# A change to a kernel

A Trainium2 kernel in raw Bass. Each change is traced through the code before it is run; then its result is given, and at the end why.

## The inputs

From the reference program:

~~~python
D_MODEL = 2048
BATCH = 1
SEQ = 256
DEPTH = 1
CONV_CH = 1024
CONV_K = 31
N_HEADS = 8
QK_NOPE = 128
QK_ROPE = 64
V_HEAD = 128
QK_HEAD = QK_NOPE + QK_ROPE
Q_LORA = 768
KV_LORA = 512
ATTN_CH = N_HEADS * V_HEAD
MIX_WIDTH = CONV_CH + ATTN_CH
IN_COLS = 2 * CONV_CH + Q_LORA + KV_LORA + QK_ROPE
ROPE_THETA = 10000.0
Q_BLOCK = 128
D_FF = ((8 * D_MODEL // 3 + 255) // 256) * 256
EPS = 1e-6
HEAD_DIM = 128
N_GDN_HEADS = 8
N_MOBA_HEADS = 8
GDN_WIDTH = N_GDN_HEADS * HEAD_DIM
MOBA_WIDTH = N_MOBA_HEADS * HEAD_DIM
MIX_WIDTH_2 = GDN_WIDTH + MOBA_WIDTH
IN_PROJ_WIDTH = 4 * GDN_WIDTH + 2 * N_GDN_HEADS + 3 * MOBA_WIDTH
GDN_CONV = 4
GDN_CHUNK = 64
MOBA_BLOCK = 256
MOBA_TOPK = 3
MOBA_Q_CHUNK = 64
REL_BUCKETS = 32
REL_MAX_DIST = 128
MEM_LEN = 256
N_XATTN_HEADS = 4
XATTN_WIDTH = N_XATTN_HEADS * HEAD_DIM
D_FF_2 = 5632
FFN_CONV = 3
NEG = -1e30
_drawn_inputs = setup_inputs
def setup_inputs(seed=0):
    out = dict(first_inputs(seed))
    for name, value in second_inputs(seed + 1).items():
        if name != "x":
            out[name + "_2"] = value
    return out
def setup_inputs(seed=0):
    import zlib
    import numpy as np
    out = dict(_drawn_inputs(seed))
    spreads = {}
    factors = {'conv_ln_b': 3.629,
     'mix_norm_g_2': 4.787,
     'gdn_norm_g_2': 8.0,
     'moba_norm_g_2': 23.018,
     'xattn_norm_g_2': 8.0,
     'mem_norm_g_2': 8.0,
     'ffn_norm_g_2': 6.32,
     'ffn_conv_b_2': 22.25,
     'final_norm_g_2': 8.026}
    for name, (base, spread) in spreads.items():
        noise = np.random.default_rng([zlib.crc32(name.encode()), seed]).standard_normal(out[name].shape)
        drawn = base * np.exp(spread * noise) if base else spread * noise
        out[name] = __import__('jax').numpy.asarray(drawn.astype(out[name].dtype))
    for name, factor in factors.items():
        out[name] = (out[name] * factor).astype(out[name].dtype)
    return out
~~~

## The kernel

This version passes the check below. Parts that the changes do not touch are left out, as marked.

~~~python
import math
from contextlib import ExitStack
import numpy as np
import concourse.bass as bass
from concourse import mybir
F32 = mybir.dt.float32
F32R = mybir.dt.float32r
I32 = mybir.dt.int32
ACT = mybir.ActivationFunctionType
ALU = mybir.AluOpType
AX = mybir.AxisListType
P = 128
T = 256
# ... lines 14 to 33 left out
KB = 1024
COLUMNS = {}
_at = 0
for _name, _n in [("pre_mix", 16), ("q_norm", 6), ("kv_norm", 4), ("conv_b", 8), ("conv_ln_g", 8),
                  ("conv_ln_b", 8), ("conv_out", 8), ("attn_out", 8), ("post_mix", 16), ("pre_ffn", 16),
                  ("post_ffn", 16), ("mix2", 16), ("gdn_norm", 1), ("moba_norm", 1), ("xattn", 16),
                  ("mem", 16), ("ffn2", 16), ("ffn_conv_b", 44), ("final", 16), ("conv_w", 8 * CONV_K),
# ... lines 41 to 45 left out
def constants():
    c = {}
    c["ident"] = np.eye(P, dtype=np.float32)
# ... lines 49 to 59 left out
    c["rope_m"] = np.stack([rot, dup, dup @ rot], 1)
# ... lines 61 to 81 left out
class Milestones:
    def __init__(self, sem, names):
        self.sem, self.names, self.n = sem, names, 0
    def reach(self, ins, name):
        assert self.names[self.n] == name, (self.names[self.n], name)
        self.n += 1
        ins.then_inc(self.sem, 1)
    def wait(self, eng, name):
        eng.wait_ge(self.sem, self.names.index(name) + 1)
class Chain:
    def __init__(self, sem):
        self.sem, self.n = sem, 0
    def step(self, ins):
        self.n += 1
        ins.then_inc(self.sem, 1)
    def sync(self, eng):
        eng.wait_ge(self.sem, self.n)
    def link(self, eng, ins):
        self.step(ins)
        self.sync(eng)
def build(nc, A, out):
    with ExitStack() as ctx:
        def sem(name):
            return ctx.enter_context(nc.semaphore(name))
        base = (nc.sbuf_base + 31) // 32 * 32
        def sb(name, shape, dt=F32, at=None):
            return nc.alloc_sbuf_tensor_at(name, shape, dt, offset=at)
        top = [base]
        def room(nbytes):
            a = top[0]
            top[0] += (nbytes + 31) // 32 * 32
            assert top[0] <= nc.sbuf_usable_end, (top[0], nc.sbuf_usable_end)
            return a
        xt = sb("xt", [P, DC, T], F32, room(16 * KB))
        a_x2 = room(32 * KB)
        x2 = sb("x2", [P, DC, 2, T], F32R, a_x2)
        tx = sb("tx", [P, 32, T], F32, a_x2)
        a_raw = room(RAW * 8 * KB)
        w_raw = sb("w_raw", [P, RAW, KC, W], F32, a_raw)
        w_lo = sb("w_lo", [P, RAW, KC, W], F32R, a_raw)
        w_hi = sb("w_hi", [P, HIS, HALF, W], F32R, room(HIS * 4 * KB))
        a_ar = room(88 * KB)
        h2 = sb("h2", [P, FC, 2, T], F32R, a_ar)
        ar = sb("ar", [P, 88, T], F32, a_ar)
        cols = sb("cols", [P, NCOL], F32, room(4 * NCOL))
        ident = sb("ident_s", [P, P], F32, room(4 * P))
        ones = sb("ones", [P, P], F32, room(4 * P))
        a_half = room(4 * KB)
        half = sb("half", [P, 4, T], F32, a_half)
        a_gate, a_up = room(4 * KB), room(4 * KB)
        gate = sb("gate", [P, 4, T], F32, a_gate)
        up = sb("up", [P, 4, T], F32, a_up)
        rs_x = sb("rs_x", [P, T], F32, room(KB))
        a_ssq = room(4 * KB)
        ssq = sb("ssq", [P, 4, T], F32, a_ssq)
        st_y = sb("st_y", [P, T], F32, room(KB))
        st_v = sb("st_v", [P, T], F32, room(KB))
        small = sb("small", [P, 2, 64], F32, room(512))
        rs_col = sb("rs_col", [P, 3, TT], F32, room(32))
        def col(name, k=0, n=1, rows=P):
            b, size = COLUMNS[name]
            return cols[0:rows, b + k:b + k + n]
        ps = ctx.enter_context(nc.psum_tensor("ps", [P, 8, W], F32))
        M1 = 0
# ... lines 146 to 154 stand in the diff
        RQK, RBETA, RG = 85, 86, 87
        AT, QK, UU, BB0, TM, VB, OG = 57, 65, 73, 81, 24, 16, 16
        GC, L2SQ, MOSQ = 57, 65, 33
        BI0, BI1, O2B = 57, 24, 77
        bias2_lo = sb("bias2_lo", [P, 5, 384], F32, a_ar + BI0 * KB)
        bias2_hi = sb("bias2_hi", [P, 3, 384], F32, a_ar + BI1 * KB)
        wide_tmp = sb("wide_tmp", [P, 8, T], F32, a_gate)
        XK, XVN, XQ = 0, 8, 12
        XP_AT, XT_AT = 36, 44
        XM = 20
        rel_hot = sb("rel_hot", [BUCKETS, 384], F32, a_gate)
        rel_neg = sb("rel_neg", [H, 384], F32, a_gate + 2 * KB)
        rel_b = sb("rel_b", [BUCKETS, H], F32, a_up)
        rel_e = sb("rel_e", [H, 384], F32, a_up + KB)
        xq1 = sb("xq1", [P, 6, 2, T], F32R, a_ar + 64 * KB)
        xm2 = sb("xm2", [P, DC, 2, T], F32R, a_ar + 24 * KB)
        masks = sb("masks_s", [P, 8, P], F32, a_ssq)
        nk = sb("nk", [P, 2, 2 * H], F32, room(128))
        rel_d = nc.dram_tensor("rel_d", [H, 384], F32, kind="Internal").ap()
        rel_s = nc.dram_tensor("rel_s", [H, P, 384], F32, kind="Internal").ap()
        def w_cols(w, at, width):
            v = w.rearrange("(c p) n -> p c n", p=P)
            return lambda i, k0, kn: [(slice(0, kn), slice(0, width), v[:, k0:k0 + kn, at:at + width])]
        def w_loop(w, at, step=W):
            v = w.rearrange("(c p) n -> p c n", p=P)
            return lambda i, k0, kn: [(slice(0, kn), slice(0, W), v[:, k0:k0 + kn, bass.ds(i * step + at, W)])]
        def w_heads(w, per, h0, n, off, width):
            v = w.rearrange("(c p) (h d) -> p c h d", p=P, d=per)
            return lambda i, k0, kn: [
                (k, slice(0, n * width), v[:, k0 + k, h0:h0 + n, off:off + width]) for k in range(kn)]
        def w_twice(w, at, shift):
            v = w.rearrange("(c p) n -> p c n", p=P)
            return lambda i, k0, kn: [(slice(0, kn), slice(b, b + n), v[:, k0:k0 + kn, at:at + n])
                                      for b, n in ((0, shift), (shift, P - shift))]
        FULL = [0, 128, 256, 384]
        def group(src, tiles, kc=KC, at=FULL, out=None, kind="z", parts=1, p0=0, banks=None):
            return dict(src=src, tiles=tiles, kc=kc, at=at, out=out, kind=kind, parts=parts, p0=p0, banks=banks)
# ... lines 192 to 268 left out
                g.per_unit += [len(gr["at"])] * (2 * gr["tiles"])
# ... lines 270 to 325 left out
        def load(sp, g):
            def body(i):
                for j in range(g.tiles):
                    gr, jj = group_of(g, j)
                    sp.wait_ge(products, used(g, i, 2 * j, 2 * slot_lag(g, i, j) - 1))
                    if g.name == "conv_in" and j == 0:
                        for k0, done in ((0, w_first), (HALF, w_loaded[slot(g, 0)])):
                            for ks, cs, src in gr["src"](i, k0, HALF):
                                sp.dma_start(w_raw[:, slot(g, 0), k0:k0 + HALF, cs], src).then_inc(done, 16)
                        continue
                    for ks, cs, src in gr["src"](i, jj * gr["kc"], gr["kc"]):
                        sp.dma_start(w_raw[:, slot(g, j), ks, cs], src).then_inc(w_loaded[slot(g, j)], 16)
# ... lines 338 to 341 left out
        def unit(g, u):
            gr, _ = group_of(g, u // 2)
            return gr, u // 2, slice(HALF * (u % 2), HALF if u % 2 == 0 else gr["kc"]), slice(0, gr["at"][-1] + P)
        def split_act(act, g, i, u):
            _, j, ks, cs = unit(g, u)
# ... lines 347 to 351 left out
            nc.scalar.activation(w_hi[:, u % HIS, 0:ks.stop - ks.start, cs], w_raw[:, slot(g, j), ks, cs], ACT.Copy)\
                .then_inc(hi_done, 1)
        def split_dve(dve, g, i, u):
            _, j, ks, cs = unit(g, u)
            dve.wait_ge(hi_done, g.u0 + u + 1 + i * g.units)
            nc.vector.tensor_tensor(w_lo[:, slot(g, j), ks, cs], w_raw[:, slot(g, j), ks, cs],
                                    w_hi[:, u % HIS, 0:ks.stop - ks.start, cs].bitcast(F32), ALU.subtract)\
                .then_inc(lo_done, 1)
        def pair(gr, b):
            M = len(gr["at"])
            if M == 1:
                return 0, 1, slice(b * P, (b + 1) * P), ps[:, gr["banks"]:gr["banks"] + 1, :]
            n = min(2, M - 2 * b)
            if gr["form"] == "narrow":
                return 2 * b, n, slice(0, T), ps[:, gr["banks"] + b, 0:n * T].rearrange("p (c t) -> p c t", c=n)
            first = gr["banks"] + 2 * b
            return 2 * b, n, slice(0, T), ps[:, first:first + n, :]
# ... lines 369 to 373 left out
        def evict_act(act, g, i, gr):
            e = g.e0 + gr["e"] + i * g.ops
            M = len(gr["at"])
# ... lines 377 to 389 left out
            if g.name in STREAM_STAT:
# ... lines 391 to 397 left out
                where, base_c, step = gr["out"]
                y, sq = chunk(where, base_c, step, i, M), sq_buf[gr["n"] % 2]
                if isinstance(q, int) and q == parts - 1:
                    act.wait_ge(evicted, e + 1)
                    nc.scalar.activation(sq[:, 0:2, :], y[:, 0:2, :], ACT.Square).then_inc(sq_half, 1)
                    act.wait_ge(evicted, e + 2)
                    nc.scalar.activation(sq[:, 2:4, :], y[:, 2:4, :], ACT.Square).then_inc(squares, 1)
                else:
                    act.wait_ge(evicted, e + 2)
                    nc.scalar.activation(sq[:], y, ACT.Square).then_inc(squares, 1)
# ... lines 408 to 430 left out
        def mix_evict(act, g, i, gr):
# ... lines 432 to 438 left out
            for b in range(2):
                c, n, _, bank = pair(gr, b)
                group_ready(act, g, i, gr, b)
                ins = nc.scalar.activation(sq_buf[q % 2][:, c:c + n, :], bank, ACT.Square)
# ... lines 443 to 446 left out
                for m in range(c, c + n):
                    nc.scalar.activation(where[:, base_c + m, :], bank[:, m - c, :], ACT.Copy,
                                         scale=col("post_mix", 4 * q + m)).then_inc(geared, 1)
        def evict_dve(dve, g, i, gr):
# ... lines 451 to 457 left out
            M = len(gr["at"])
            f = g.f0 + i
            kind = gr["kind"]
            if kind == "v":
                where, base_c, step = gr["out"]
                dve.wait_ge(col_in, 16 * (g.column + 1))
                for t in range(TT):
                    group_ready(dve, g, i, gr, t)
                    c = base_c + t * step
# ... lines 467 to 469 left out
            if gr["form"] == "narrow" and kind == "add":
                _, base_c, step = gr["out"]
                for b in range(2):
                    c, n, _, bank = pair(gr, b)
                    x = chunk(xt, base_c + c, step, i, n)
                    group_ready(dve, g, i, gr, b)
                    nc.vector.tensor_tensor(x, x, bank, ALU.add).then_inc(evicted, 1)
                return
            if gr["form"] == "narrow":
                assert kind == "z"
                where, base_c, step = gr["out"]
                for b in range(2):
                    c, n, h, bank = pair(gr, b)
                    group_ready(dve, g, i, gr, b)
                    nc.vector.tensor_tensor(chunk(where, base_c + c, step, i, n)[:, :, h], bank[:, :, h],
# ... lines 485 to 487 left out
            if kind == "add":
                _, base_c, step = gr["out"]
                a0 = g.a0 + gr["e"] + i * g.ops
                def add_low(b):
                    c, n, _, banks = pair(gr, b)
                    x = chunk(xt, base_c + c, step, i, n)
                    dve.wait_ge(half_out, h0 + b + 1)
                    nc.vector.tensor_tensor(x, x, banks[:, :, T:2 * T], ALU.add).then_inc(add_half, 1)
                def add_high(b):
                    c, n, _, _ = pair(gr, b)
                    x = chunk(xt, base_c + c, step, i, n)
# ... lines 499 to 518 left out
            else:
                where, base_c, step = gr["out"]
                dst = lambda c, n: chunk(where, base_c + c, step, i, n)
                whole = chunk(where, base_c, step, i, M)
# ... lines 523 to 590 left out
        def chunk(where, first, step, i, n=None):
            if isinstance(i, int):
                c = first + i * step
                return where[:, c, :] if n is None else where[:, c:c + n, :]
            c = bass.ds(i * step + first, n or 1)
            return where[:, c, :].rearrange("p a n -> p (a n)") if n is None else where[:, c, :]
        def bc(v, n):
            return (v if isinstance(v, bass.AP) else v[:]).unsqueeze(1).to_broadcast([P, n, T]) if n > 1 else (v if isinstance(v, bass.AP) else v[:]).unsqueeze(1)
# ... lines 599 to 639 left out
        def multiply(pe, g, *stats, between=None, filler=None, at=FIRST + 1):
            def body(i, first=0, last=g.units):
                for u in range(first, last):
                    if filler and u:
                        next(filler, None)
                    gr, j, ks, _ = unit(g, u)
# ... lines 646 to 648 left out
                    pe.wait_ge(*g.needs(gr["p0"] + jj * gr["kc"] + ks.stop))
# ... lines 650 to 656 left out
                    w_h = lambda k, c: w_hi[:, u % HIS, k - ks.start, c]
                    w_l = lambda k, c: w_lo[:, slot(g, j), k, c]
                    x = lambda k: g.x(gr["p0"] + jj * gr["kc"] + k)
                    first = n == 0 and not (g.name == "w_out" and gr["p0"])
                    if gr["form"] == "swap":
                        for t in range(TT):
                            bank = ps[:, gr["banks"] + t, :]
                            tok = slice(t * P, (t + 1) * P)
                            for k in range(ks.start, ks.stop):
                                nc.tensor.matmul(bank, x(k)[:, 0, tok], w_h(k, slice(0, W)),
                                                 start=(n == 0 and k == 0), stop=False)
                                nc.tensor.matmul(bank, x(k)[:, 1, tok], w_h(k, slice(0, W)), start=False, stop=False)
                                nc.tensor.matmul(bank, x(k)[:, 0, tok], w_l(k, slice(0, W)), start=False,
                                                 stop=(final and k == ks.stop - 1)).then_inc(products, 1)
                        continue
                    for m, c0 in enumerate(gr["at"]):
                        cs = slice(c0, c0 + P)
                        if n == 0 and stats and u > FIRST and first_turn(i) and gr["banks"] + m == SUM_BANK[stats[-1]]:
                            pe.wait_ge(st_var, roots_before(stats[-1]) + 1)
                        if gr["form"] == "wide":
                            bank = ps[:, gr["banks"] + m, :]
                            for k in range(ks.start, ks.stop):
                                nc.tensor.matmul(bank, w_h(k, cs), x(k).rearrange("p a n -> p (a n)"),
                                                 start=(n == 0 and k == 0), stop=False)
                            for k in range(ks.start, ks.stop):
                                ins = nc.tensor.matmul(bank[:, T:2 * T], w_l(k, cs), x(k)[:, 0, :],
                                                       start=False, stop=(final and k == ks.stop - 1))
                        else:
                            out_m = ps[:, gr["banks"] + m // 2, m % 2 * T:(m % 2 + 1) * T]
                            last_m = m % 2 == 1 or m == len(gr["at"]) - 1
                            for k in range(ks.start, ks.stop):
# ... lines 688 to 690 left out
                                ins = nc.tensor.matmul(out_m, w_l(k, cs), x(k)[:, 0, :], start=False,
                                                       stop=(final and k == ks.stop - 1 and last_m))
# ... lines 693 to 794 left out
        def prep_dve(dve, name, src, gain, square=None, c0=0, count=None):
            off, n, first = PREPS[name]
            x2 = PREP_TO.get(name, x2_)
            for c in range(c0, c0 + (count or n)):
                dve.wait_ge(x_hi, off + c + 1)
                hi = x2[:, first + c, 0, :].bitcast(F32)
                if gain is None:
                    ins = nc.vector.tensor_tensor(x2[:, first + c, 1, :], src(c), hi, ALU.subtract)
                else:
                    ins = nc.vector.scalar_tensor_tensor(x2[:, first + c, 1, :], src(c), gain(c), hi,
# ... lines 805 to 808 left out
        def prep_steps_act(act, name, src, gain, ready, after=None, first=None):
# ... lines 810 to 917 left out
        def root_act(act, name, n):
# ... lines 919 to 925 left out
            act_chain.link(act, nc.scalar.activation(y, v, ACT.Ln))
# ... lines 927 to 946 left out
        def newton(dve, v, y, dst):
            dve_chain.link(dve, nc.vector.scalar_tensor_tensor(v, v, -0.5, y, ALU.mult, ALU.mult))
            dve_chain.link(dve, nc.vector.tensor_tensor(v, v, y, ALU.mult))
            return nc.vector.scalar_tensor_tensor(dst, v, 1.5, y, ALU.add, ALU.mult)
        act_chain = Chain(sem("act_chain"))
        dve_chain = Chain(sem("dve_chain"))
        def source(whole, first):
            f = lambda c: whole[:, first + c, :]
            f.whole, f.first = whole, first
            return f
        def gain_of(name):
            return lambda c: col(name, c)
        def banks_out(name):
            g = G[name]
            return lambda c: (evicted, g.e0 + c // 2 + 1)
        xs = source(xt, 0)
# ... lines 963 to 969 stand in the diff
        C3 = 2 * math.pi - C1 - C2
        def rope_tables_dve(dve):
# ... lines 972 to 978 stand in the diff
            rope.wait(dve, "ang")
            rope.reach(nc.vector.tensor_scalar(tmp_n, ang, 1 / (2 * math.pi), 12582912.0, ALU.mult, ALU.add), "t")
            rope.wait(dve, "t")
            rope.reach(nc.vector.tensor_scalar(tmp_n, tmp_n, -12582912.0, None, ALU.add), "n")
            rope.wait(dve, "n")
            yield
            for k, c in enumerate((C1, C2, C3)):
                rope.reach(nc.vector.scalar_tensor_tensor(tmp_r, tmp_n, -c, ang if k == 0 else tmp_r,
                                                          ALU.mult, ALU.add), f"r{k + 1}")
                rope.wait(dve, f"r{k + 1}")
            yield
            rope.reach(nc.vector.tensor_scalar(tmp_c, tmp_r, math.pi / 2, None, ALU.add), "c1")
            rope.wait(dve, "c1")
            rope.reach(nc.vector.tensor_scalar(tmp_n, tmp_c, math.pi, -2 * math.pi, ALU.is_gt, ALU.mult), "c2")
            rope.wait(dve, "c2")
            rope.reach(nc.vector.tensor_tensor(tmp_c, tmp_c, tmp_n, ALU.add), "c3")
            rope.wait(dve, "c3")
            dve_chain.link(dve, nc.vector.tensor_scalar(tmp_c, tmp_c, PI, -PI, ALU.min, ALU.max))
            rope.reach(nc.vector.tensor_scalar(tmp_r, tmp_r, PI, -PI, ALU.min, ALU.max), "s2")
            yield
        def rope_tables_act(act):
            yield from idle(13)
            rope.wait(act, "s2")
            act.wait_ge(dve_chain.sem, 2)
            rope_s.reach(nc.scalar.activation(ar[:, SIN, :], tmp_r, ACT.Sin), "sin")
            rope_s.reach(nc.scalar.activation(ar[:, COS, :], tmp_c, ACT.Sin), "cos")
            yield
        def rope_pe(pe):
            pe.wait_ge(evicted, G["w_out"].e0)
            for c in range(4):
                nc.tensor.matmul(ps[:, 4 + c, 0:T], rope_m[:, 0, :], ar[:, Q1 + 8 + c, :], start=True, stop=True)
            for k in range(2):
                last = nc.tensor.matmul(ps[:, 4 + k, T:2 * T], rope_m[:, 1 + k, :], ar[:, Z1 + 26, :],
                                        start=True, stop=True)
            rope_t.reach(last, "rot")
        def rope_dve(dve):
            rope_s.wait(dve, "cos")
            rope_t.wait(dve, "rot")
            q = ar[:, Q1 + 8:Q1 + 12, :]
# ... lines 1018 to 1027 stand in the diff
            act.wait_ge(group_out, g.g0 + 2 * k + 2)
            v = ar[:, Z1 + 8 + 4 * k:Z1 + 12 + 4 * k, :]
            nc.scalar.activation(v, v, ACT.Sigmoid).then_inc(u_sig, 1)
            yield
        def conv_steps(dve):
            for k in range(2):
                dve.wait_ge(u_sig, k + 1)
                nc.vector.tensor_tensor(ar[:, U1 + 4 * k:U1 + 4 * k + 4, :], ar[:, Z1 + 4 * k:Z1 + 4 * k + 4, :],
                                        ar[:, Z1 + 8 + 4 * k:Z1 + 12 + 4 * k, :], ALU.mult).then_inc(u_done, 1)
                dve.wait_ge(u_done, k + 1)
                yield
                mine = range(4 * k, min(4 * k + 4, CV))
                for s in range(CONV_K):
                    if s:
                        dve.wait_ge(tap1, 4 * k * CONV_K + len(mine) * s)
                    for c in mine:
                        y, u = ar[:, Z1 + c, :], ar[:, U1 + c, :]
                        w = col("conv_w", c * CONV_K + CONV_K - 1 - s)
                        if s == 0:
                            nc.vector.tensor_scalar(y, u, w, col("conv_b", c), ALU.mult, ALU.add).then_inc(tap1, 1)
# ... lines 1048 to 1053 left out
        diag_x2 = [sb(f"diag{k}", [P, DG, P], F32, a_x2 + at * KB) for k, at in enumerate((20, 0))]
        diag_ar = [sb(f"diag_tail{k}", [P, CONV_K - DG, P], F32, a_ar + 57 * KB + at) for k, at in enumerate((0, 3584))]
# ... lines 1056 to 1058 left out
        def diag_steps(act):
            act.wait_ge(products, AHEAD_P + G["uq"].p0)
            act.wait_ge(aux_loaded, 16 * N_AUX)
            for k, c in enumerate((CC - 1, CV)):
                for s in range(CONV_K):
                    nc.scalar.activation(diag(k, s), ident[:], ACT.Copy,
                                         scale=col("conv_w", c * CONV_K + CONV_K - 1 - s)).then_inc(diag_done, 1)
# ... lines 1066 to 1091 left out
        ATTN = {a.name: a for a in ATTN}
        scored, biased, maxed = sem("scored"), sem("biased"), sem("maxed")
        exped, p_normed, p_inv = sem("exped"), sem("p_normed"), sem("p_inv")
        p_turned, p_kept = sem("p_turned"), sem("p_kept")
        o_summed, o_kept = sem("o_summed"), sem("o_kept")
        def vn(a):
            n = a.heads
            return ar[:, a.vn:a.vn + n, :].rearrange("p c t -> p (c t)")\
                .rearrange("p (k h d) -> p k h d", k=TT, h=n)
        def attn_scores(pe, a, h):
            w0, w1 = a.widths
            n = a.first + h
            if n >= 2:
                pe.wait_ge(biased, n - 1)
            bank = ps[:, 4 + n % 2, :]
            for t, w, at in ((0, w0, 0), (1, w1, w0)):
# ... lines 1108 to 1116 stand in the diff
            n = a.first + h
            pe.wait_ge(p_normed, n + 1)
            if n >= 1:
                pe.wait_ge(p_kept, n)
            s = a.s_buf[:, 2 * (n % 2):2 * (n % 2) + 2, :].rearrange("p c t -> p (c t)")
            for t, at, w in ((0, 0, w0), (1, w0, w1)):
                for k in range(w // P):
                    last = nc.tensor.transpose(ps[:, 6, k * T + t * P:k * T + (t + 1) * P],
                                               s[:, at + k * P:at + (k + 1) * P], ident[:])
            last.then_inc(p_turned, 1)
        def attn_weigh(pe, a, h):
            w0, w1 = a.widths
            n = a.first + h
            pe.wait_ge(p_kept, n + 1)
            if n >= 1:
                pe.wait_ge(o_kept, n)
# ... lines 1133 to 1168 left out
        def attn_keep(act, a, h):
# ... lines 1170 to 1177 left out
            else:
                act_chain.step(nc.scalar.activation(pt[:, T + P:2 * T], ps[:, 6, T + P:2 * T], ACT.Copy))
# ... lines 1180 to 1191 left out
        def attn_bias(dve, a, h):
# ... lines 1193 to 1198 left out
            bank = ps[:, 4 + n % 2, 0:w0 + w1]
            if a.bias:
                ins = nc.vector.scalar_tensor_tensor(s, bank, a.scale, a.bias(h), ALU.mult, ALU.add)
            else:
                ins = nc.vector.tensor_scalar(s, bank, a.scale, None, ALU.mult)
# ... lines 1204 to 1206 left out
            for t, at, w in ((0, 0, w0), (1, w0, w1)):
                ins = nc.vector.tensor_reduce(m[:, t:t + 1], s[:, at:at + w], AX.X, ALU.max, negate=True)
                if t == 0:
                    dve_chain.step(ins)
            dve_chain.sync(dve)
            ins.then_inc(maxed, 1)
        def attn_norm(dve, a, h):
# ... lines 1214 to 1220 left out
            dve_chain.step(nc.vector.tensor_scalar(s[:, 0:w0], s[:, 0:w0], m[:, 8:9], None, ALU.mult))
            dve_chain.sync(dve)
# ... lines 1223 to 1240 left out
        def cross_pe(pe):
# ... lines 1242 to 1250 left out
            def turn(h):
# ... lines 1252 to 1254 left out
                for t in range(TT):
                    for k in range(TT):
                        last = nc.tensor.transpose(ps[:, 2 + h % 2, k * T + t * P:k * T + (t + 1) * P],
                                                   xp[:, 2 * h + t, k * P:(k + 1) * P], ident[:])
# ... lines 1259 to 1325 left out
        hn_sq, hn_rows, hn_root = sem("hn_sq"), sem("hn_rows"), sem("hn_root")
        hn_var = sem("hn_var")
        hn_done, hn_spread, hn_used = sem("hn_done"), sem("hn_spread"), sem("hn_used")
        SPREADS = {"l2": 0, "gdn": 8, "moba": 12}
        HN_AT = {"l2": 0, "gdn": 1, "moba": 2}
        HN_SQ = {"l2": 0, "gdn": 2, "moba": 3}
        def headnorm_squares(act, src, sq, r):
            nc.scalar.activation(sq(r), span(src, 8 * r, 8), ACT.Square).then_inc(hn_sq, 1)
        def headnorm_root(act, name):
            k = HN_AT[name]
            act.preload_act_table_set(LN_EXP)
            act.wait_ge(hn_var, k + 1)
            act_chain.link(act, nc.scalar.activation(st_y[0:48, :], st_v[0:48, :], ACT.Ln))
            nc.scalar.activation(st_y[0:48, :], st_y[0:48, :], ACT.Exp, scale=-0.5).then_inc(hn_root, 1)
        def headnorm_pe(pe, name, n, sq, rows):
            k, s0 = HN_AT[name], HN_SQ[name]
# ... lines 1342 to 1348 stand in the diff
                if h % 8 == 7:
                    yield
            p0 = SPREADS[name]
            pe.wait_ge(hn_done, k + 1)
            for hp in range(n // 2):
                if hp >= 4:
                    pe.wait_ge(hn_used, p0 + hp - 3)
                for hh in range(2):
                    last = spread(4 + hp % 4, hh, rows, 2 * hp + hh)
                last.then_inc(hn_spread, 1)
# ... lines 1359 to 1368 stand in the diff
            k = HN_AT[name]
            dve.wait_ge(hn_rows, k + 1)
            v, y = st_v[0:48, :], st_y[0:48, :]
            nc.vector.tensor_scalar(v, ps[0:48, 7, 0:T], scale, EPS, ALU.mult, ALU.add).then_inc(hn_var, 1)
            yield
            dve.wait_ge(hn_root, k + 1)
            dve_chain.link(dve, newton(dve, v, y, y))
            two_parts(dve, rows, y, st_y[32:48, :]).then_inc(hn_done, 1)
            yield
            p0 = SPREADS[name]
            for hp in range(n // 2):
                dve.wait_ge(hn_spread, p0 + hp + 1)
                v2 = span(src, 2 * hp, 2).rearrange("p c t -> p (c t)")
                if extra and hp < 4:
                    ins = nc.vector.scalar_tensor_tensor(v2, v2, extra, ps[:, 4 + hp % 4, :], ALU.mult, ALU.mult)
                else:
                    ins = nc.vector.tensor_tensor(v2, v2, ps[:, 4 + hp % 4, :], ALU.mult)
# ... lines 1386 to 1394 stand in the diff
            pool.dma_start(rel_neg[:], A["hot_neg"]).then_inc(rel_in, 16)
            pool.dma_start(rel_b[:], A["rel_bias_2"]).then_inc(rel_in, 16)
            pool.wait_ge(rel_sb, 1)
            pool.dma_start(rel_d, rel_e[:]).then_inc(rel_out, 16)
            pool.wait_ge(rel_out, 16)
            pool.dma_start(rel_s, rel_d.unsqueeze(1).to_broadcast([H, P, 384])).then_inc(rel_out, 16)
            pool.wait_ge(rel_out, 32)
        def rel_back_pool(pool):
            for h in range(H):
                s = h * P * 384
                b = bias2_lo[:, h, :] if h < 5 else bias2_hi[:, h - 5, :]
                pool.dma_start(b[:, 0:P], bass.AP(rel_s.tensor, s + 255, [[383, P], [1, P]]))\
                    .then_inc(rel_back, 16)
                pool.dma_start(b[:, P:P + T], bass.AP(rel_s.tensor, s + 127, [[383, P], [1, T]]))\
                    .then_inc(rel_back, 16)
        mask_in = sem("mask_in")
# ... lines 1411 to 1427 left out
        def gconv_taps(dve, b):
# ... lines 1429 to 1432 left out
            for s in range(GDN_K):
                if s:
                    dve.wait_ge(gc_tap, b * 15 + 4 * s)
                for m in range(4):
                    c = 4 * b + m
                    y, u = ar[:, GC + 4 * (b % 2) + m, :], ar[:, ZA + c, :]
                    w = col("gdn_conv", c * GDN_K + GDN_K - 1 - s)
                    if s == 0:
                        ins = nc.vector.tensor_scalar(y, u, w, None, ALU.mult)
                    else:
                        if s == GDN_K - 1 and m == 3:
                            dve.wait_ge(gc_tap, b * 15 + 15)
                        ins = nc.vector.scalar_tensor_tensor(y[:, s:T], u[:, 0:T - s], w, y[:, s:T],
# ... lines 1446 to 1479 left out
            yield from idle(4)
        NP = 2 * H
        LV = 7
        def prob(base, t=ar):
            return t[:, base:base + 8, :].rearrange("p c t -> p (c t)").rearrange("p (n k) -> p n k", k=P)
        k_of = lambda h, c: ar[:, ZA + 8 + h, c * P:(c + 1) * P]
        q_of = lambda h, c: ar[:, ZA + h, c * P:(c + 1) * P]
        v_of = lambda h, c: ar[:, ZA + 16 + h, c * P:(c + 1) * P]
        at_, qk_, uu_, tt_ = prob(AT), prob(QK), prob(UU), prob(TM)
        vb_, kk_ = prob(VB), prob(ZA + 8)
        dt_ = ww_ = u_ = prob(0, wide_tmp)
        def half_prob(base, t=ar):
            return t[:, base:base + 4, :].rearrange("p c t -> p (c t)").rearrange("p (n k) -> p n k", k=P)
        bb_ = [half_prob(BB0), half_prob(0, half)]
        wt_, s1_ = bb_
        qdec_ = half_prob(TM)
# ... lines 1496 to 1502 stand in the diff
        b_nat = small[:, :, 48:64]
        gl_nat = small[:, 0, 0:16]
        eg_nat = small[:, 1, 0:16]
        def part(v, s):
            return v[:, 8 * s:8 * s + 8, :]
        def pb(n0, n=4):
            return ps[:, n0:n0 + n, :].rearrange("p b t -> p (b t)").rearrange("p (n k) -> p n k", k=P)
        def mask(l, n):
            return masks[:, l:l + 1, :].to_broadcast([P, n, P])
        half_of = lambda s: range(8 * s, 8 * s + 8)
        levels = range(1, LV)
        gt = Milestones(sem("gdn_pe"), ["g_nat", "G_row", "nat", "kk0", "G_rows0", "G_rows1", "b_rows0", "kk1", "b_rows1",
                                        "qk0", "qk1", "vt0", "vt1", "kt0", "kt1", "I_T0", "I_T1"] +
                        [f"{x}{l}{s}" for l in levels for x in ("W", "UW", "TR") if (l, x) != (LV - 1, "TR") for s in range(2)] +
                        ["u", "wT", "S1", "wS", "o"])
        gs = Milestones(sem("gdn_act"), ["beta", "ea", "e", "l", "x0", "x1", "qdec0", "dt0", "qdec1", "dt1", "vb0", "k0", "T00", "T01"] +
                        [f"{x}{l}{s}" for l in levels for x in ("W", "T") if (l, x) != (LV - 1, "T") for s in range(2)] +
                        ["u", "wT", "S1", "o"])
        gv = Milestones(sem("gdn_dve"), ["ya", "ny", "ab", "m", "sp", "g", "g_nat", "G_row", "nat", "gd", "dt0", "nk", "dt1",
                                         "at0a", "at0", "at1a", "at1", "qk0", "qk1", "vb1", "U00", "U01", "k1", "qd"] +
                        [f"U{l}{s}" for l in levels for s in range(2)] + ["vnew"])
        gp = Milestones(sem("gdn_pool"), ["B00", "B01", "qk0", "qk1"] + [f"B{l}{s}" for l in levels for s in range(2)])
# ... lines 1525 to 1529 left out
            pool.wait_ge(mask_in, 16)
            for s in range(2):
                gv.wait(pool, f"at{s}")
                level(0, s)
            for s in range(2):
                gv.wait(pool, f"qk{s}")
                gp.reach(nc.gpsimd.tensor_tensor(part(qk_, s), part(qk_, s), mask(7, NP // 2), ALU.mult), f"qk{s}")
            for s in range(2):
                gv.wait(pool, f"U0{s}")
                level(1, s)
            for l in levels:
                if l < LV - 1:
                    for s in range(2):
                        gt.wait(pool, f"W{l}{s}")
                        level(l + 1, s)
        def mixer_dve(dve):
# ... lines 1546 to 1551 stand in the diff
            yield
            next(l2)
            next(taps)
            yield
            next(l2)
            rel_dve(dve)
            next(taps)
            yield
            next(l2)
            next(taps)
            finish(taps)
            yield
            ba = ar[0:48, BA, :]
            gv.reach(ts(sp_v, ba, col("dt_bias", rows=48), None, ALU.add), "ya")
            gv.wait(dve, "ya")
            gv.reach(ts(sp_y, sp_v, -1.0, None, ALU.mult), "ny")
# ... lines 1568 to 1593 left out
            dve_chain.link(dve, nc.vector.tensor_copy(G_nat, ps[:, 7, 0:32].rearrange("p (c k) -> p c k", c=2)))
            dve_chain.link(dve, nc.vector.tensor_copy(b_nat, ps[:, 7, 32:64].rearrange("p (c k) -> p c k", c=2)))
# ... lines 1596 to 1599 left out
            def decays(s):
                gt.wait(dve, f"G_rows{s}")
                for h in range(4 * s, 4 * s + 4):
                    for c in range(2):
                        ins = ts(dt_[:, 2 * h + c, :], pb(6, 2)[:, 2 * h + c - 8 * s, :],
                                 G_nat[:, c, 8 + h:9 + h], 0.0, ALU.subtract, ALU.min)
                        if (h, c) != (4 * s + 3, 1):
                            dve_chain.step(ins)
                dve_chain.sync(dve)
# ... lines 1609 to 1612 left out
            dve_chain.link(dve, nc.vector.tensor_copy(nk[:, 0, :].rearrange("p (h c) -> p c h", c=2), b_nat[:, :, 0:H]))
            dve_chain.link(dve, nc.vector.tensor_copy(nk[:, 1, 0:NP:2], gl_nat[:, H:2 * H]))
# ... lines 1615 to 1635 left out
            gv.reach(tt(part(vb_, 1), pb(6, 2), nk[:, 0, 8:16].unsqueeze(2).to_broadcast([P, 8, P]), ALU.mult), "vb1")
            for s in range(2):
                gp.wait(dve, f"B0{s}")
                gv.reach(tt(part(uu_, s), ident[:].unsqueeze(1).to_broadcast([P, 8, P]), bb_[s], ALU.subtract), f"U0{s}")
            yield
            gt.wait(dve, "kt1")
            gv.reach(tt(part(kk_, 1), pb(6, 2), nk[:, 1, 8:16].unsqueeze(2).to_broadcast([P, 8, P]), ALU.mult), "k1")
# ... lines 1643 to 1684 left out
        def mixer_act(act):
# ... lines 1686 to 1697 left out
            gs.reach(nc_a(small[0:48, 0, 0:1], col("a_log", rows=48), ACT.Exp), "ea")
# ... lines 1699 to 1725 left out
            def scaled(out, k, name):
                for n in range(8):
                    ins = nc_a(out[:, n, :], pb(4, 2)[:, n, :], ACT.Copy, scale=nk[:, k, n:n + 1])
                    if n < 7:
                        act_chain.step(ins)
# ... lines 1731 to 1777 left out
                    attn_probs(act, a, h)
                yield
                if h < H:
                    attn_keep(act, a, h)
                    if h == H - 1:
                        silu_z(act, 0)
                    yield
            act.wait_ge(o_kept, 2 * H)
            headnorm_squares(act, moba_src, moba_sq, 0)
            yield
            yield
        def gdn_sq(r):
            return wide_tmp[:]
        def moba_sq(r):
            return ar[:, MOSQ:MOSQ + 8, :]
        def mixer_pe(pe, hn):
# ... lines 1794 to 1799 stand in the diff
            yield
            next(l2)
            yield
            rel_pe(pe)
            yield
            pe.wait_ge(rel_sb, 1)
            for _ in range(4):
                next(l2)
                yield
            gv.wait(pe, "g")
            pe.wait_ge(hn_used, 8)
            for c in range(2):
                last = tr(ps[:, 7, 48 * c:48 * c + 48], sp_v[:, c * P:(c + 1) * P], ident[0:48, 0:48])
            gt.reach(last, "g_nat")
            yield
            gv.wait(pe, "g_nat")
# ... lines 1816 to 1822 left out
            for k, row in enumerate((row_g, row_b)):
                for c in range(2):
                    tr(ps[:, 7, 32 * k + 16 * c:32 * k + 16 * c + 16], row[0:16, c * P:(c + 1) * P], ident[0:16, 0:16])
            gt.reach(mm(ps[:, 7, 64:80], ones[:], g_nat[:, 0, 0:16], start=True, stop=True), "nat")
            def grams(bank, s, right, name):
                for n in half_of(s):
                    last = mm(pb(bank, 2)[:, n - 8 * s, :], k_of(n // 2, n % 2), right(n // 2, n % 2), start=True, stop=True)
# ... lines 1830 to 1858 left out
            def flipped(s, of, name):
                for n in half_of(s):
                    last = tr(pb(4)[:, n, :], of(n // 2, n % 2), ident[:])
# ... lines 1862 to 1871 left out
            def turned(s, name):
                for n in half_of(s):
                    last = tr(pb(4)[:, n, :], uu_[:, n, :], ident[:])
# ... lines 1875 to 1961 left out
        def conv_norms_act(act):
# ... lines 1963 to 1968 left out
            for k in range(2):
                act.wait_ge(applied, 3 + k)
                for c in range(4 * k, 4 * k + 4):
                    nc.scalar.activation(ar[:, Z1 + c, :], ar[:, Z1 + c, :], ACT.Silu, bias=col("conv_ln_b", c),
                                         scale=col("conv_ln_g", c)).then_inc(ln_out, 1)
# ... lines 1974 to 1984 left out
        def mean_fold(dve, k):
            y = span(u_src, 4 * k, 4)
            v = half[:, 2 * k:2 * k + 2, :]
            dve_chain.link(dve, nc.vector.tensor_tensor(v, y[:, 0:2, :], y[:, 2:4, :], ALU.add))
            nc.vector.tensor_tensor(ssq[:, 2 + k, :], v[:, 0, :], v[:, 1, :], ALU.add).then_inc(summed, 1)
        def conv_out_dve(dve):
            dve.wait_ge(conv_pe, 2)
            for c in range(CV, CC):
                nc.vector.tensor_scalar(ar[:, Z1 + c, :], ps[:, 2 + c - CV, 0:T], col("conv_b", c), None, ALU.add)\
# ... lines 1994 to 2031 left out
            nc.scalar.activation(sq_buf[1][:, 3:4, :], span(attn_src, 7, 1), ACT.Square).then_inc(squares, 1)
            yield
        def attention_rest_dve(dve, taps):
            for h in range(H):
                for _ in range(3):
                    next(taps, None)
                if h == 6:
                    reduce_dve(dve, "attn", 0, 4)
                yield
        def apply(dve, src, n, first=0):
            v = span(src, first, n)
            nc.vector.tensor_tensor(v, v, bc(st_y, n), ALU.mult).then_inc(applied, 1)
            apply.n += 1
            dve.wait_ge(applied, apply.n)
        apply.n = 0
        ADDS = 6
# ... lines 2048 to 2055 stand in the diff
            sp.dma_start(cols[:, 0:DC], A["cols"][:, 0:DC]).then_inc(cols_first, 16)
            for g in GEMMS:
                load(sp, g)
# ... lines 2059 to 2067 stand in the diff
            pool.dma_start(pos_i[:], A["positions"].partition_broadcast(P).rearrange("a b t -> a (b t)")).then_inc(aux_loaded, 16)
            pool.dma_start(causal[:], A["causal"]).then_inc(aux_loaded, 16)
            pool.dma_start(rope_m[:], A["rope_m"]).then_inc(aux_loaded, 16)
            column_pool(pool, 0, rs_kv, "kv")
            rel_pool(pool)
            gdn_pool(pool)
            gt.wait(pool, f"W{LV - 1}1")
            gp.wait(pool, f"B{LV - 1}1")
            rel_back_pool(pool)
            gt.wait(pool, "o")
            pool.wait_ge(biased, 2 * H)
            pool.dma_start(ar[:, MEM:MEM + DC, :], A["mem"]).then_inc(mem_in, 16)
            column_pool(pool, 2, rs_x, "mem")
        def norm(name):
            return {"x": (D, rs_x[:]), "q": (768, rs_x[:]), "kv": (512, rs_kv), "mean": (1024, None),
                    "ln": (1024, st_y[:]), "conv": (1024, st_y[:]), "attn": (1024, st_y[:]), "mix": (D, st_y[:]),
# ... lines 2084 to 2101 left out
        def _(act):
# ... lines 2103 to 2184 left out
            prep_act(act, "gdn", og_src, lambda c: col("gdn_norm"), lambda c: (applied, 6 + 2 * ADDS + 1), None, "mix2b", 0, 4)
            headnorm_root(act, "moba")
            silu_z(act, 1)
            prep_act(act, "gdn", og_src, lambda c: col("gdn_norm"), lambda c: (applied, 6 + 2 * ADDS + 2), None, None, 4, 4)
            prep_act(act, "moba", moba_src, lambda c: col("moba_norm"), lambda c: (hn_used, 16))
# ... lines 2190 to 2213 left out
        def _(dve):
# ... lines 2215 to 2325 left out
            prep_dve(dve, "gdn", og_src, lambda c: col("gdn_norm"), None, 0, 4)
# ... lines 2327 to 2330 left out
            prep_dve(dve, "gdn", og_src, lambda c: col("gdn_norm"), None, 4, 4)
            finish(hn)
            prep_dve(dve, "moba", moba_src, lambda c: col("moba_norm"))
# ... lines 2334 to 2352 left out
        def _(pe):
# ... lines 2354 to 2366 left out
            attention_pe(pe, ATTN["latent"], [lambda e: e.wait_ge(*all_evicted("ukv")()), lambda e: e.wait_ge(*groups_out("ukv")()),
                                              lambda e: rope_o.wait(e, "k")], conv)
# ... lines 2369 to 2390 left out
def layout(inputs):
# ... lines 2392 to 2405 left out
    parts["conv_w"] = taps(a["conv_w"][0])
# ... lines 2407 to 2430 left out
~~~

## The check

Each version is built for the chip and then run in the instruction-level simulator with its race detector on. The run must end, and the outputs must be finite and agree with the reference within bounds. A version can fail by a data race, a semaphore race, a deadlock, NaN or inf, wrong values, a read of memory that it has not written, or a refusal by the build. The simulator fills memory that was never written with NaN and refuses most reads of bytes that still belong to an earlier tile.

## Change 1, to the kernel above

~~~diff
--- before.py
+++ after.py
@@ -146,9 +146,9 @@
         MEM = 57
         Z1 = 0
         U1, Q1, K1, VN1, O1 = 27, 36, 48, 64, 72
-        KPE, COS, SIN = 80, 81, 82
+        KPE, COS, SIN, KPO = 80, 81, 82, 86
         causal = sb("causal_s", [P, 384], F32, a_ar + 83 * KB)
-        rope_m = sb("rope_s", [P, 3, P], F32, a_ar + 85 * KB)
+        rope_m = sb("rope_s", [P, 3, P], F32, a_ar + 84 * KB + 512)
         rs_kv = ar[:, 87, :]
         pos_i = sb("pos_i", [P, T], I32, a_ar + 72 * KB)
         ZA, ZZ, BA, ZB, VN2 = 0, 0, 32, 33, 49
@@ -963,7 +963,7 @@
         rope = Milestones(sem("rope_v"), ["f", "ang", "t", "n", "r1", "r2", "r3", "c1", "c2", "c3", "s2"])
         rope_s = Milestones(sem("rope_s"), ["sin", "cos"])
         rope_t = Milestones(sem("rope_t"), ["rot"])
-        rope_o = Milestones(sem("rope_o"), ["qs", "ks", "qc", "kc", "q", "k"])
+        rope_o = Milestones(sem("rope_o"), ["qs", "ks", "qc", "kc", "q", "k_even", "k"])
         ang, tmp_n, tmp_r, tmp_c = (ar[:, 73 + k, :] for k in range(4))
         PI = 3.1415925
         C1, C2 = 6.28125, 0.0019350051879882812
@@ -972,7 +972,7 @@
             yield from idle(8)
             dve.wait_ge(cols_loaded, 16)
             dve.wait_ge(aux_loaded, 16 * N_AUX)
-            dve_chain.step(nc.vector.tensor_tensor(sel[:], ident[0:48, 0:16], ident[0:48, 32:48], ALU.add))
+            dve_chain.step(nc.vector.tensor_tensor(sel[:], ident[:, 0:16], ident[:, 32:48], ALU.add))
             rope.reach(nc.vector.tensor_copy(tmp_r, pos_i[:]), "f")
             rope.wait(dve, "f")
             rope.reach(nc.vector.tensor_scalar(ang, tmp_r, col("inv_freq"), None, ALU.mult), "ang")
@@ -1018,10 +1018,11 @@
             rope_o.reach(nc.vector.tensor_tensor(ar[:, 8:12, :], ps[:, 4:8, 0:T], bc(ar[:, SIN, :], 4), ALU.mult), "qs")
             rope_o.reach(nc.vector.tensor_tensor(ar[:, 12, :], ps[:, 5, T:2 * T], ar[:, SIN, :], ALU.mult), "ks")
             rope_o.reach(nc.vector.tensor_tensor(q, q, bc(ar[:, COS, :], 4), ALU.mult), "qc")
-            rope_o.reach(nc.vector.tensor_tensor(ar[:, KPE, :], ps[:, 4, T:2 * T], ar[:, COS, :], ALU.mult), "kc")
+            rope_o.reach(nc.vector.tensor_tensor(ar[:, 13, :], ps[:, 4, T:2 * T], ar[:, COS, :], ALU.mult), "kc")
             rope_o.wait(dve, "kc")
             rope_o.reach(nc.vector.tensor_tensor(q, q, ar[:, 8:12, :], ALU.add), "q")
-            rope_o.reach(nc.vector.tensor_tensor(ar[:, KPE, :], ar[:, KPE, :], ar[:, 12, :], ALU.add), "k")
+            rope_o.reach(nc.vector.tensor_tensor(ar[0:64, KPE, :], ar[0:64, 13, :], ar[0:64, 12, :], ALU.add), "k_even")
+            rope_o.reach(nc.vector.tensor_tensor(ar[64:P, KPO, :], ar[64:P, 13, :], ar[64:P, 12, :], ALU.add), "k")
         u_sig, u_done, tap1 = sem("u_sig"), sem("u_done"), sem("tap1")
         def glu_act(act, k):
             g = G["conv_in"]
@@ -1108,9 +1109,8 @@
                 q = ar[:, a.q + h, t * P:(t + 1) * P]
                 last = nc.tensor.matmul(bank[:, at:at + w], q, ar[:, a.k + h, 0:w], start=True, stop=not a.pe)
                 if a.pe:
-                    rows = slice(64 * (h % 2), 64 * (h % 2) + 64)
-                    last = nc.tensor.matmul(bank[:, at:at + w], ar[rows, a.q + 8 + h // 2, t * P:(t + 1) * P],
-                                            ar[rows, KPE, 0:w], start=False, stop=True)
+                    last = nc.tensor.matmul(bank[:, at:at + w], ar[:, a.q + 8 + h // 2, t * P:(t + 1) * P],
+                                            ar[:, KPO if h % 2 else KPE, 0:w], start=False, stop=True)
             last.then_inc(scored, 1)
         def attn_turn(pe, a, h):
             w0, w1 = a.widths
@@ -1342,7 +1342,7 @@
             for h in range(n):
                 if h % 8 == 0:
                     pe.wait_ge(hn_sq, s0 + h // 8 + 1)
-                last = nc.tensor.matmul(ps[0:48, 7, 0:T], zsel[:, 15 - h:63 - h], sq(h // 8)[:, h % 8, :],
+                last = nc.tensor.matmul(ps[:, 7, 0:T], zsel[:, 15 - h:15 + P - h], sq(h // 8)[:, h % 8, :],
                                         start=(h == 0), stop=(h == n - 1))
                 if h == n - 1:
                     last.then_inc(hn_rows, 1)
@@ -1359,10 +1359,10 @@
                 if hp % 2:
                     yield
         def spread(bank, hh, rows, h):
-            return nc.tensor.matmul(ps[:, bank, hh * T:(hh + 1) * T], sel[:, h:h + 1].to_broadcast([48, P]),
+            return nc.tensor.matmul(ps[:, bank, hh * T:(hh + 1) * T], sel[:, h:h + 1].to_broadcast([P, P]),
                                     rows, start=True, stop=True)
         def two_parts(dve, rows, v, v_lo):
-            dve_chain.link(dve, nc.vector.tensor_copy(rows, v))
+            dve_chain.link(dve, nc.vector.tensor_copy(rows[0:48, :], v))
             low = rows[32:48, :]
             return nc.vector.tensor_tensor(low, v_lo, low.bitcast(F32), ALU.subtract)
         def headnorm_dve(dve, name, src, n, scale, rows, extra=None):
@@ -1386,9 +1386,15 @@
                 ins.then_inc(hn_used, 1)
                 if hp % 2:
                     yield
+        rows_clear = sem("rows_clear")
         rel_in, rel_ps, rel_sb, rel_out, rel_back = (sem(n) for n in ("rel_in", "rel_ps", "rel_sb", "rel_out", "rel_back"))
         def rel_pool(pool):
             pool.wait_ge(products, AHEAD_P + G["qkv_a"].p0)
+            pool.memset(rows_r[32:64], 0.0).then_inc(rows_clear, 1)
+            pool.memset(rows_r[64:P], 0.0).then_inc(rows_clear, 1)
+            pool.memset(zsel, 0.0).then_inc(rows_clear, 1)
+            pool.wait_ge(rows_clear, 3)
+            pool.memset(zsel[:, 15:48:32], 1.0).then_inc(rows_clear, 1)
             column_pool(pool, 1, rs_x, "mix2")
             pool.dma_start(masks[:], A["masks"]).then_inc(mask_in, 16)
             pool.dma_start(rel_hot[:], A["hot"]).then_inc(rel_in, 16)
@@ -1496,7 +1502,7 @@
         qd_ = ar[:, ZA:ZA + 8, P:T]
         sp_v, sp_y, sp_t = (half[0:48, k, :] for k in range(3))
         row_b, row_g = half[0:48, 3, :], half[0:48, 1, :]
-        rows_r = sb("rows_r", [48, 3, T], F32R, a_ar + RQK * KB)
+        rows_r = sb("rows_r", [P, 3, T], F32R, a_ar + RQK * KB)
         rows_hn, rows_b, rows_g = (rows_r[:, k, :] for k in range(3))
         g_nat = st_v[:, 0:96].rearrange("p (c k) -> p c k", c=2)
         G_nat = small[:, :, 32:48]
@@ -1546,6 +1552,7 @@
             tt, ts = nc.vector.tensor_tensor, nc.vector.tensor_scalar
             a = ATTN["moba"]
             e0 = G["mix2b"].e0
+            dve.wait_ge(rows_clear, 4)
             l2 = headnorm_dve(dve, "l2", l2_src, 16, 1.0, rows_hn, extra=P ** -0.5)
             taps = gconv_taps(dve, 5)
             next(taps)
@@ -1794,6 +1801,7 @@
             mm, tr = nc.tensor.matmul, nc.tensor.transpose
             a = ATTN["moba"]
             e0 = G["mix2b"].e0
+            pe.wait_ge(rows_clear, 4)
             l2 = headnorm_pe(pe, "l2", 16, l2_sq, rows_hn)
             pe.wait_ge(evicted, e0)
             next(l2)
@@ -2048,8 +2056,8 @@
         block = ctx.enter_context(nc.Block())
         N_AUX = 4
         mem_in, out_done, start_v, start_p = sem("mem_in"), sem("out_done"), sem("start_v"), sem("start_p")
-        zsel = sb("zsel", [P, 64], F32, room(256))
-        sel = sb("sel", [48, 16], F32R, room(64))
+        zsel = col("conv_w", 0, P + 16)
+        sel = sb("sel", [P, 16], F32R, room(64))
         applied, ln_out, x_added, out_ready = sem("applied"), sem("ln_out"), sem("x_added"), sem("out_ready")
         @block.sync
         def _(sp):
@@ -2059,9 +2067,8 @@
         @block.gpsimd
         def _(pool):
             pool.memset(ones[:], 1.0).then_inc(start_p, 1)
-            pool.memset(zsel[:], 0.0).then_inc(start_p, 1)
-            pool.wait_ge(start_p, 2)
-            pool.memset(zsel[:, 15:48:32], 1.0).then_inc(start_p, 1)
+            pool.memset(ar[64:P, KPE, :], 0.0).then_inc(start_p, 1)
+            pool.memset(ar[0:64, KPO, :], 0.0).then_inc(start_p, 1)
             pool.wait_ge(xt_loaded[-1], 16)
             pool.dma_start(cols[:, DC:NCOL], A["cols"][:, DC:NCOL]).then_inc(cols_loaded, 16)
             pool.dma_start(ident[:], A["ident"]).then_inc(aux_loaded, 16)
~~~

### Trace

1. The hunks in order.
   - Constants: `KPO = 86` is new, and `rope_m` moves from 85 KB to 84.5 KB inside `ar`.
   - Rope milestones: `rope_o` gains "k_even".
   - `sel` is computed on 128 rows instead of 48.
   - `rope_dve`: "kc" goes to chunk 13, and the sum goes to `ar[0:64, KPE]` and `ar[64:P, KPO]`.
   - `attn_scores`: the pe product contracts over all 128 rows and picks KPE or KPO.
   - `headnorm_pe`: the output is `ps[:, 7, 0:T]` with a 128-wide slice of `zsel`.
   - `spread` and `two_parts`: 128-row stationary operand, copy into `rows[0:48, :]`.
   - `rel_pool`: four memsets with semaphore `rows_clear`.
   - `rows_r` becomes 128 rows.
   - `mixer_dve` and `mixer_pe` wait for `rows_clear` 4.
   - `zsel` becomes a view of the `conv_w` columns, and `sel` is `[P, 16]`.
   - Pool start: two `zsel` memsets and a wait go, and memsets of the zero halves of KPE and KPO come.

2. Bytes in `ar`. `causal` is 384 * 4 = 1536 bytes, 83 KB to 84.5 KB. `rope_m` is 3 * 128 * 4 = 1536 bytes, 84.5 KB to 86 KB. KPO is 86 to 87 KB, and `rs_kv` is chunk 87. The old `rope_m` end of 86.5 KB would have hit KPO; the moved offset closes that. Other printed phase-one users include O1 72 to 79, SIN 82, COS 81, `ang` to `tmp_c` 73 to 76, and the diag tails 57 to 64. None meets 80 or 86.

3. Does a zero half get lost or stay unwritten? Pool writes rows 64 to 127 of chunk 80 and rows 0 to 63 of chunk 86. DVE writes rows 0 to 63 of 80 ("k_even") and rows 64 to 127 of 86 ("k"). The four pieces are disjoint and fill both chunks. Both starts, 0 and 64, are quadrant starts, and each add has both inputs in the same quadrant, so the Vector hang described by the Trainium skill ("VectorE: DVE Perf Modes") does not arise.

4. Rope data. Is chunk 13 free? Chunk 12 was already scratch, and it belongs to the same GLU gate block (Z1+12..15, k = 1) as 13, read by one multiply. The same ordering therefore frees both. The q, kv and k inputs lie beyond, with `Z1 + 26` as the raw key. `rope_o.wait(dve, "kc")` is count 4, so "qs", "ks", "qc" and "kc" are complete before the sums. "k" is now index 6, count 7, looked up by name. `attention_pe` waits by `rope_o.wait(e, "k")`, so it needs 7 increments, which covers "k_even".

5. Score arithmetic. Chunk `a.q + 8 + h // 2` holds head h even in rows 0 to 63 and h odd in rows 64 to 127, as the old `rows` slice shows. h = 0: KPE, upper rows times zero. h = 3: KPO, rows 0 to 63 times zero. h = 7: KPO. The q chunks are full, because `q` is written on all 128 rows by "q". The sums equal the old ones.

6. Is the Pool memset ordered before the PE read of KPE? It increments `start_p` to 2 and 3. The old code also brought `start_p` to 3, its third increment being the last `zsel` write that PE read. Consumer waits on `start_p` are in left-out lines. A PE wait for the old `zsel` had to be for 3, and the total is still 3. Whether that wait stands ahead of the attention cannot be read from the printed lines. The increments come from one queue; the skill calls the GpSimd queue strict FIFO. The removed `wait_ge(start_p, 2)` guarded only the two overlapping `zsel` memsets; the new ones are disjoint from each other.

7. `zsel` width and pattern. The columns are 144 of the 248 in `conv_w`. h = 0: 15:143; h = 8: 7:135; h = 15: 0:128. Ones stand at 15 and 47, so they land at output rows h and 32 + h. All other rows up to 127 receive sums of zeros. The old 48 rows are reproduced.

8. Who still reads `conv_w`? The DVE taps and `diag_steps` on ACT read it in the first mixer. Pool overwrites it only after `pool.wait_ge(products, AHEAD_P + G["qkv_a"].p0)`. The products counted there follow the first block's output projection and feed-forward, which need the conv results. ACT's diagonals go through `diag_done` to PE, and the taps reach PE through the conv output. `gconv_taps` uses `gdn_conv`, another column block. This closes on the count.

9. Overlapping memsets: `memset(zsel, 0.0)` is the third increment, `wait_ge(rows_clear, 3)` follows, and then comes the strided ones write as the fourth. The total is 4, and both consumers ask for 4. As all three earlier increments are required, the ones write cannot overtake the zeros, even between Q7 cores.

10. `rows_r` as 128 rows covers 85 to 88 KB on all partitions. Earlier contents are `rope_m`, KPO, `rs_kv` and the tail of `h2` (88 chunks, ending at 88 KB). The same `products` wait stands after the down projection has consumed `h2`. Phase-two neighbours: BB0 81 to 84, UU 73 to 80, MEM 57 to 72, `bias2_lo` 57 to 64.5, O2B 77 to 84 if it is eight chunks. None enters 85 to 87, so the zeros survive.

11. Are all 128 rows of the moving operand finite? The memsets write 32 to 63 and 64 to 127. `two_parts` copies 0 to 47 and subtracts in 32 to 47 afterwards. Rows 48 to 127 stay zero; 0 to 47 come from `v`. The DVE copy needs the zeros first: `dve.wait_ge(rows_clear, 4)` comes before `headnorm_dve` is entered. `sel` is ident[:, 0:16] + ident[:, 32:48], zero in rows 16 to 31 and 48 to 127, and with the moving rows finite no NaN meets a zero weight. Shapes agree: `rows[0:48, :]` against the 48-row `v`. Left-out direct writers of `rows_b` or `rows_g`, if any, cannot be checked.

12. PSUM bank 7. The output now reaches quadrants 2 and 3 and sets or clears their bits. The DVE read is still `ps[0:48, 7, 0:T]`. `start=(h == 0)` already cleared the bank for quadrants 0 and 1. A neighbour using all 128 rows of bank 7 would have met those quadrants before, so its existing ordering also covers the new ones. Only a user confined to rows 64 to 127 would be new, and none is printed.

13. Deadlock? `mixer_pe` now waits for Pool before `evicted`. In `rel_pool` Pool first waits for products counted before qkv_a plus `AHEAD_P`, and its four memsets precede the DMAs of `rel_pool`. `mixer_pe` already depended on later work of that function through `rel_sb`, fed from `rel_hot`. The memsets depend on nothing from the mixer, so no printed cycle forms.

14. Legality. Memsets touch SBUF only, and the starts are 0, 32 and 64 with lengths that stay within 128 partitions. `rows_r[32:64]` is F32R; the Trainium skill does not say that memset refuses that dtype. The value is zero, so rounding is not a question. Space shrinks: `zsel` gives back 256 bytes, and `sel` still takes 64 per partition.

15. Weighing. No certain fault emerges. The remaining risks are the left-out `start_p` wait of PE and the builder's view of an F32R memset. The riskiest new access is the reuse of `conv_w` and chunks 85 to 87 while older readers might remain; `pool.wait_ge(products, AHEAD_P + G["qkv_a"].p0)` closes it, and `wait_ge(rows_clear, 4)` on PE and DVE closes the reading side. The forecast is that the version passes.

Verdict before the run: it passes the check (chance of passing: 80 in 100).

### Result

The version was refused by the build.

~~~text
AssertionError: memset: ap has dtype dt.float32r, which MEMSET cannot write (the compiler back end fails NEFF generation with NCC_IXCG864, an ISA check); memset a float32 bitcast of the access pattern instead, ap.bitcast(dt.float32), which fills it with the constant's float32 bits (a float32r matmul truncates the low 12 mantissa bits of whatever the tile holds)
  line 2434, in kernel: build(nc, aps, out)
  line 2067, in build: @block.gpsimd
  line 2079, in _: rel_pool(pool)
  line 1393, in rel_pool: pool.memset(rows_r[32:64], 0.0).then_inc(rows_clear, 1)
~~~

## Trying a fix

The message refuses a memset whose access pattern has dtype float32r. Its innermost frame, line 1393, is the first added memset in `rel_pool`, on `rows_r[32:64]`; lines 2079, 2067 and 2434 are callers. Change 1 widened `rows_r`, which is F32R, to P rows and added this fill. Steps 14 and 15 left the dtype as an open risk. The next line fills `rows_r[64:P]` with the same dtype and would stop next. The repair has to write the same zero bytes through an F32 view. Bitcasting at the two memsets does this and leaves `rows_r` F32R for the `spread` products. The other memsets that the change adds write `zsel`, a view of F32 `cols`, and F32 `ar`, so they need no bitcast.

~~~diff
--- before.py
+++ after.py
@@ -1391,6 +1391,6 @@
         def rel_pool(pool):
             pool.wait_ge(products, AHEAD_P + G["qkv_a"].p0)
-            pool.memset(rows_r[32:64], 0.0).then_inc(rows_clear, 1)
-            pool.memset(rows_r[64:P], 0.0).then_inc(rows_clear, 1)
+            pool.memset(rows_r[32:64].bitcast(F32), 0.0).then_inc(rows_clear, 1)
+            pool.memset(rows_r[64:P].bitcast(F32), 0.0).then_inc(rows_clear, 1)
             pool.memset(zsel, 0.0).then_inc(rows_clear, 1)
             pool.wait_ge(rows_clear, 3)
~~~

Both fills become F32 memsets of the same bytes, and zero has the same bits in both dtypes. The count of `rows_clear` stays 4 and no space is added. The remaining risk is a fault that the refusal hid: the `start_p` waits, the last readers of chunks 85 to 87 and of the `conv_w` columns rest on left-out lines. The printed orderings look sufficient, so a pass is the likelier outcome. Chance of passing: 77 in 100.

The patched version failed with a data race.

~~~text
RaceCondition: Serialization hazard (Pool instruction with Q7 core 4 writing SBUF partitions 64-79 then Pool instruction with Q7 core 0 writing SBUF partitions 64-79): the earlier instruction is Pool instruction #5 and engine Pool is only synchronized with Pool instructions through #4 when the current instruction issues; two Q7 cores both reading, or both writing, the same 16 SBUF partitions at the same time can corrupt data and hang the Pool engine (seen on trn2 hardware). Make the Pool engine wait for the earlier instruction's completion before it issues the current one.
Earlier instruction:
I-759 :  PL Memset out=[dt.float32@ones_59_set:[[128, 128], [1, 128]]] mode=Const constant=1065353216  update:S[start_p]++1
Current instruction:
I-760 :  PL Memset out=[dt.float32@ar_56_set+1462272:[[22528, 64], [1, 256]]] mode=Const constant=0  update:S[start_p]++1
~~~

### A second try, on top of the first

The first try cured the dtype refusal; this race was hidden behind it. I-759, Pool instruction #5, is the `ones` memset and I-760 is `ar[64:P, KPE, :]`. Q7 cores count from the operand's start: on partitions 64-79 `ones` uses core 4 and the next fill core 0, and Pool is synchronized only through #4. Change 1 removed `wait_ge(start_p, 2)` and set the offset fill directly behind `ones`. A wait for 1 must separate them. In `rel_pool` `memset(zsel, 0.0)` starts at 0, behind fills starting at 32 and 64, so `rows_clear` must reach 2 first. `rows_r[32:64]` likewise puts core 0 where `ar[0:64, KPO, :]` used core 2; a wait for `start_p` 3 after the startup fills settles that.

~~~diff
--- before.py
+++ after.py
@@ -1393,4 +1393,5 @@
             pool.memset(rows_r[32:64].bitcast(F32), 0.0).then_inc(rows_clear, 1)
             pool.memset(rows_r[64:P].bitcast(F32), 0.0).then_inc(rows_clear, 1)
+            pool.wait_ge(rows_clear, 2)
             pool.memset(zsel, 0.0).then_inc(rows_clear, 1)
             pool.wait_ge(rows_clear, 3)
@@ -2068,6 +2069,8 @@
         def _(pool):
             pool.memset(ones[:], 1.0).then_inc(start_p, 1)
+            pool.wait_ge(start_p, 1)
             pool.memset(ar[64:P, KPE, :], 0.0).then_inc(start_p, 1)
             pool.memset(ar[0:64, KPO, :], 0.0).then_inc(start_p, 1)
+            pool.wait_ge(start_p, 3)
             pool.wait_ge(xt_loaded[-1], 16)
             pool.dma_start(cols[:, DC:NCOL], A["cols"][:, DC:NCOL]).then_inc(cols_loaded, 16)
~~~

Every printed pair of Pool memsets that puts different cores on one group of partitions now has a completed wait between. No increment is added, and each count waited for comes from earlier memsets on the same queue, so no deadlock follows. The `aux_loaded` DMAs now also stand behind the zero halves. Left-out readers of `conv_w`, chunk 86 and bank 7 remain the risk; a pass is likelier than not. Chance of passing: 74 in 100.

The patched version passed the check.

The run confirms that, with both bitcasts and the new waits, the version passes in the simulator; it was not run on a chip. The patch cures both faults. Whether `products` already orders `rows_r[32:64]` behind the startup fills, so that `pool.wait_ge(start_p, 3)` is not needed, rests on left-out lines. The first try's "The printed orderings look sufficient" was wrong, as the race showed.

## Why change 1 failed

The rule for the refusal comes from the build's message: MEMSET cannot write float32r, whatever the constant. Before the change no printed memset wrote `rows_r`, and `ones` and `zsel` were `F32`. As 0.0 is all zero bits, the mantissa bits that a float32r matmul truncates are zero already.

The refusal hid a second fault with another rule. A Pool compute instruction counts its Q7 cores from the start partition of the operand, 16 partitions to a core, and program order does not hold one core back for another. Two instructions that both read, or both write, the same 16 partitions with different cores need a completed wait or an explicit drain between them, even where their bytes are disjoint. On trn2 this hazard is real. Before the change the printed startup memsets of `ones` and `zsel` all started at partition 0, so each group of partitions kept its core and they needed no wait for this rule.

On a chip. The build refuses this version, so no program exists and nothing reaches a chip.

The trace in hindsight. Step 14 went wrong. It found the operand ("`rows_r[32:64]` is F32R") and dismissed the question with "The value is zero, so rounding is not a question". The refusal concerns the instruction's output dtype, whatever the constant. The declaration `rows_r = sb("rows_r", [P, 3, T], F32R, ...)` beside the new memset showed the pair. Step 15 named the risk, yet ranked the reuse of `conv_w` and chunks 85 to 87 above it.

Step 6 missed the race. It leaned on the GpSimd queue being strict FIFO, which gives no completion order between Q7 cores, and compared the two new fills only with each other. The pair that raced is `ones` and `ar[64:P, KPE, :]`, whose bytes are disjoint too. Step 9 considered the Q7 cores only for the ones write over the zeros, and passed over the `zsel` fill behind the two `rows_r` fills with their other start partitions; the patched version puts a wait there. Steps 8 and 10 state what precedes `G["qkv_a"].p0` without a printed line that shows the order of the products.

To carry over. When a change adds a memset on a tensor that so far was written only by copies or arithmetic, look up the tensor's declared dtype: MEMSET cannot write float32r, even for 0.0; memset a float32 bitcast of the access pattern instead, as the message puts it. When Pool memsets follow one another with different start partitions, work out which Q7 core serves each group of 16 partitions, and put a completed wait between two that differ on a group.
